# A change to a kernel

A Trainium2 kernel in raw Bass. Each change is traced through the code before it is run; then its result is given, and at the end why.

## The inputs

From the reference program:

~~~python
D_MODEL = 1024
BATCH = 1
SEQ = 256
DEPTH = 2
N_A_LAYERS = DEPTH // 2
N_B_LAYERS = DEPTH - N_A_LAYERS
D_SSM = D_MODEL
SSM_GROUP = 16
N_GROUPS = D_SSM // SSM_GROUP
STATE = 64
N_HEADS = 16
HEAD_DIM = 64
D_ATT = N_HEADS * HEAD_DIM
D_FF = 2816
CONV_W = 3
Q_BLOCK = 128
EPS = 1e-6
DT_MIN = 1e-3
DT_MAX = 1e-1
N_HEADS_A = 16
N_KV_A = 4
HEAD_DIM_A = 64
WINDOW = 128
N_HEADS_B = 8
KEY_DIM_B = 128
VAL_DIM_B = 128
CONV_K = 4
CHUNK = 64
NUM_BUCKETS = 32
MAX_DISTANCE = 128
DN_ALPHA = (2 * DEPTH) ** 0.25
DN_BETA = (8 * DEPTH) ** -0.25
LN_EPS = 1e-5
NORM_EPS = 1e-6
NEG_INF = -1e30
Q_A = N_HEADS_A * HEAD_DIM_A
KV_W = N_KV_A * HEAD_DIM_A
QK_B = N_HEADS_B * KEY_DIM_B
V_B = N_HEADS_B * VAL_DIM_B
CONV_CH = 2 * QK_B + V_B
SPLIT_SIZES = (Q_A, KV_W, KV_W, CONV_CH, N_HEADS_B, N_HEADS_B, V_B, 2 * D_MODEL)
N_IN = sum(SPLIT_SIZES)
SPLIT_POINTS = tuple(int(s) for s in np.cumsum(SPLIT_SIZES)[:-1])
_drawn_inputs = setup_inputs
def setup_inputs(seed=0):
    out = dict(first_inputs(seed))
    for name, value in second_inputs(seed + 1).items():
        if name != "x":
            out[name + "_2"] = value
    return out
def setup_inputs(seed=0):
    import zlib
    import numpy as np
    out = dict(_drawn_inputs(seed))
    spreads = {}
    factors = {'norm_mix': 5.139,
     'norm_ffn': 2.668,
     'norm_kv': 5.112,
     'norm_final': 2.723,
     'ssm_a_re': 8.0,
     'ssm_b_re': 3.231,
     'ssm_b_im': 3.204,
     'ssm_c_re': 3.255,
     'ssm_c_im': 3.207,
     'ffn_conv_b': 7.917,
     'dn_norm_g_2': 6.942,
     'sinks_2': 8.0,
     'rel_bias_2': 3.131}
    for name, (base, spread) in spreads.items():
        noise = np.random.default_rng([zlib.crc32(name.encode()), seed]).standard_normal(out[name].shape)
        drawn = base * np.exp(spread * noise) if base else spread * noise
        out[name] = __import__('jax').numpy.asarray(drawn.astype(out[name].dtype))
    for name, factor in factors.items():
        out[name] = (out[name] * factor).astype(out[name].dtype)
    return out
~~~

## The kernel

This version passes the check below. Parts that the changes do not touch are left out, as marked.

~~~python
import math
from contextlib import ExitStack
import numpy as np
import concourse.bass as bass
from concourse import mybir
F32 = mybir.dt.float32
F32R = mybir.dt.float32r
ALU = mybir.AluOpType
ACT = mybir.ActivationFunctionType
AX_X = mybir.AxisListType.X
P = 128
SEQ = 256
D = 1024
KT = D // P
TT = SEQ // P
# ... lines 16 to 23 left out
GROUPS, GH, ST = 64, 16, 64
PAIRS = GROUPS // 2
Q = 4
# ... lines 27 to 39 left out
PK, PN = 4, 512
RAW, SPL = 2, 3
# ... lines 42 to 54 left out
C_ROW = C_SID + BL
# ... lines 56 to 97 left out
def plan():
    panels, gemms = [], {}
    def add(name, w, index, ktiles, columns):
        cols = []
        for c0, c1 in columns:
            ps = []
            for k0 in range(0, ktiles, PK):
                ps.append(len(panels))
                panels.append((w, index, k0, min(PK, ktiles - k0), (c0, c1)))
            cols.append(ps)
        gemms[name] = cols
    def straight(n, start=0):
        return [(c, c + PN // 2) for c in range(start, start + n, PN)]
    def paired(n):
        return [(c, n + c) for c in range(0, n, PN // 2)]
# ... lines 113 to 115 left out
    for j in range(2):
        add(f"ssm_in{j}", "ssm_w_in", (0,), KT, straight(PN, j * PN))
    add("glu", "ssm_w_glu", (0,), KT, paired(D))
# ... lines 119 to 121 left out
    for j in range(2):
        add(f"v{j}", "kv_w", (), KT, straight(PN, D + j * PN))
    add("o", "attn_w_o", (0,), KT, straight(D))
    ffn(1, "ffn_w_up", "ffn_w_down", (1,))
    for i in range(DEPTH):
        ffn(2 + 2 * i, "ffn_w13_2", "ffn_w2_2", (i, 0))
        add(f"win{i}", "w_in_2", (i,), KT, straight(3072, 1536) + straight(1536) + straight(3072, 4624))
        for j in range(2):
            add(f"brA{i}_{j}", "w_branch_a_2", (i,), KT, straight(PN, j * PN))
# ... lines 131 to 143 left out
def build(nc, T, out):
    panels, gemms = plan()
    n_panels = len(panels)
    es = ExitStack()
    with es:
# ... lines 149 to 151 left out
        def sem(name):
            if name not in sems:
                sems[name] = es.enter_context(nc.semaphore(name))
            return sems[name]
        raw = sb("raw", [P, RAW, PK, PN])
        w_hi = sb("w_hi", [P, SPL, PK, PN], F32R)
        w_lo = sb("w_lo", [P, SPL, PK, PN], F32R)
# ... lines 159 to 171 left out
        stat = sb("stat", [P, TT, 2, 6])
        mv = sb("mv", [P, TT, 2])
# ... lines 174 to 178 left out
        def const(at, n=P):
            return cst[:, at:at + n]
# ... lines 181 to 291 left out
        hi_ready, lo_ready, panel_used = sem("hi_ready"), sem("lo_ready"), sem("panel_used")
        acc_ready = sem("acc_ready")
        acc_freed = [sem("acc_freed0"), sem("acc_freed1")]
        use, filled = {}, {}
# ... lines 296 to 309 left out
        def up_uses(name):
            nonlocal n_use
            use[name] = n_use
            for j, ps in enumerate(gemms[name]):
                pairs_at[name, j] = None if j in MERGED and j % 2 else n_use
                if pairs_at[name, j] is None:
                    turns.append((name, j))
                    continue
                for _ in range(2 if j in MERGED else 1):
                    filled[n_use] = (panel_used, ps[-1] + 1)
# ... lines 320 to 331 left out
        gemm_uses("glu")
        up_uses("up0"), gemm_uses("down0")
        spots = {}
        def turn_spot(name, k):
            spots[name] = k, 1 + sum(at == k for at, _ in spots.values())
# ... lines 337 to 355 left out
                else:
                    uses(f"decay{i}_{n - 8}", 1)
                if n >= 2:
                    uses(f"oa{i}_{n - 2}", 1)
            uses(f"decay{i}_2", 1), uses(f"decay{i}_3", 1)
            uses(f"nat{i}v", 2), uses(f"qk{i}", 4)
            for lv in range(SMALL + 1):
                for t in range(TT):
                    uses(f"Z{i}_{lv}_{t}", 1)
            uses(f"dl{i}", 7)
            gemm_uses(f"brB{i}"), gemm_uses(f"wo{i}")
            up_uses(f"up{3 + 2 * i}"), gemm_uses(f"down{3 + 2 * i}")
        def side_panel(i, n):
            j, k = SIDE + n // 2, n % 2
            ps = gemms[f"win{i}"][j]
            return j, k == len(ps) - 1, ps[k]
        def y_tiles(f, n=1):
            return A4(use["y"] + f // 4)[:, f % 4:f % 4 + n]
        def wait_filled(eng, u):
            eng.wait_ge(*filled[u])
        def freed(u):
            return acc_freed[u % 2], 1
        tsplits = {}
        def tsplit_no(name):
            if name not in tsplits:
                tsplits[name] = len(tsplits)
            return tsplits[name]
        for name in ["ffn0", "mix1", "kv", "ffn1", "final"]:
            tsplit_no(name)
        for i in range(DEPTH):
            for name in ["ln0", "delta", "mixed", "ln1"] + ["ln2"] * (i < DEPTH - 1):
                tsplit_no(f"{name}_{i}")
        norms = {n: i for i, n in enumerate(
            ["mix0", "ffn0", "mix1", "ffn1", "final"] + [f"ln{j}_{i}" for i in range(DEPTH) for j in range(3)])}
# ... lines 390 to 395 stand in the diff
            if name.startswith("ln"):
                j, i = int(name[2]), int(name[4])
                at = (i * 3 + j) * 8
                return c0[:, 48 + at:48 + at + 8], c1[:, at:at + 8]
            at = {"mix0": 0, "mix1": 8, "ffn0": 16, "ffn1": 24, "kv": 32, "final": 96}[name]
            return c0[:, at:at + 8], None
        def spot_heads(name):
            bank = turn_banks[spots[name][0]] if name in spots else acc[use[name] % 2]
            return bank[:, :].rearrange("p (h n) -> p h n", h=2)[:, :, 0:SW]
        def spot_filled(name):
            if name in spots:
                return sem(f"spot_filled{spots[name][0]}"), spots[name][1]
            return filled[use[name]]
        def spot_freed(name):
            if name in spots:
                return sem(f"spot_freed{spots[name][0]}"), spots[name][1]
            return acc_freed[use[name] % 2], use[name] // 2 + 1
        def A4(u, f=4):
            return acc[u % 2][:, :].rearrange("p (n t) -> p n t", n=f)
        def bank_parts(name, j):
            u = place(name, j)
            return [(turn_banks[half] if u is None else acc[(u + half) % 2])[:, :].rearrange("p (n s t) -> p n s t", n=2, s=2) for half in range(2)]
        def up_tiles(f, j):
            if j in MERGED:
                v = folds[:, j % 2]
            else:
                v = A4(place(f"up{f}", j))
            return v[:, 0:2], v[:, 2:4]
        def folded_no(f, j):
            return f * len(MERGED) + j - MERGED.start + 1
        def A2(u):
            return acc[u % 2][:, :].rearrange("p (t n) -> p t n", t=2)
        def A8(u):
            return acc[u % 2][:, :].rearrange("p (h m) -> p h m", h=8)
# ... lines 430 to 450 left out
        def rows_of(name):
            src = T[name]
            letters = " ".join("abcd"[:len(src.shape)])
            return src.rearrange(f"{letters} -> ({letters})").rearrange("(r c) -> r c", c=P)
        block = es.enter_context(nc.Block())
        @block.sync
        def _(sp):
# ... lines 458 to 462 left out
            def input_map():
                for r, name in enumerate(("ssm_b_re", "ssm_b_im")):
                    sp.dma_start(b_n[:, r, :, :], T[name][0].rearrange("(k a) p h -> (a p) k h", a=2)).then_inc(sem("ssm_b_in"), 16)
            def output_map():
                for r, name in enumerate(("ssm_c_re", "ssm_c_im")):
# ... lines 468 to 476 left out
            for p, (w, index, k0, kt, (c0, c1)) in enumerate(panels):
                if p >= n_panels:
                    break
                src = T[w]
                for i in index:
                    src = src[i]
                src = src[k0 * P:(k0 + kt) * P, :].rearrange("(k p) n -> p k n", p=P)
# ... lines 484 to 493 left out
                slot, half = raw[:, p % RAW, 0:kt, :], PN // 2
                if c1 == c0 + half:
                    sp.dma_start(slot, src[:, :, c0:c0 + PN]).then_inc(raw_loaded[p % RAW], 32)
                else:
                    sp.dma_start(slot[:, :, 0:half], src[:, :, c0:c0 + half]).then_inc(raw_loaded[p % RAW], 16)
                    sp.dma_start(slot[:, :, half:PN], src[:, :, c1:c1 + half]).then_inc(raw_loaded[p % RAW], 16)
            for n in range(2 * TT):
                t, c = n // 2, slice(n % 2 * PN, n % 2 * PN + PN)
# ... lines 502 to 505 left out
        def _(pool):
            step = Steps(pool, "pool_steps")
            tt = nc.gpsimd.tensor_tensor
            ts = nc.gpsimd.tensor_scalar
            def do(ins):
                step(ins)
                step.settle()
            for i, ((name, n, first),) in enumerate(COLUMN_TILES[2:], 2):
# ... lines 514 to 579 left out
        def _(act):
# ... lines 581 to 583 left out
            for i, parts in enumerate(COLUMN_TILES[:2]):
                at = 0
                for name, n in parts:
                    act.dma_start(stage[at:at + n, i, :], rows_of(name)[:n, :]).then_inc(sem("cols_in"), 16)
                    at += n
            act.dma_start(relb[:, :], T["rel_bias_2"]).then_inc(sem("buckets_in"), 16)
            act.dma_start(bsel[:, :], T["const_buckets"]).then_inc(sem("buckets_in"), 16)
            def split_hi(p):
# ... lines 592 to 597 left out
                A(w_hi[:, p % SPL, 0:kt, :], raw[:, p % RAW, 0:kt, :], ACT.Copy).then_inc(hi_ready, 1)
            def gemm(name, evacuate, after=None, columns=None, hold=False):
                for j, ps in enumerate(gemms[name][:columns]):
                    for p in ps[:-1]:
                        split_hi(p + SPL)
                    evacuate(j, place(name, j))
                    if not hold or j < len(gemms[name]) - 1:
                        split_hi(ps[-1] + SPL)
                    if after:
                        after(j, place(name, j))
            def tsplit(name, gain=None, bias=None, groups=range(4), to=xT):
                to_hi = to[:, :, 0, :]
                for g in groups:
# ... lines 611 to 613 left out
                    if gain is None:
                        A(to_hi[:, 2 * g:2 * g + 2, :], tr, ACT.Copy).then_inc(sem("xhi_ready"), 2)
                        continue
                    for k in range(2):
                        kk = 2 * g + k
                        if bias is None:
                            ins = A(to_hi[:, kk, :], tr[:, k], ACT.Copy, scale=gain[:, kk:kk + 1])
                        else:
                            ins = A(to_hi[:, kk, :], tr[:, k], ACT.Identity, scale=gain[:, kk:kk + 1], bias=bias[:, kk:kk + 1])
                        ins.then_inc(sem("xhi_ready"), 1)
            def ffn(f):
                def gate(j, u):
# ... lines 626 to 629 left out
                    if j in MERGED:
                        act.wait_ge(panel_used, gemms[f"up{f}"][j][-1] + 1)
                        for half, v in enumerate(bank_parts(f"up{f}", j)):
# ... lines 633 to 636 left out
                    if f < 2:
                        for n in range(2):
                            c = 2 * j + n
                            ins = A(h[:, n], g[:, n], ACT.Identity, scale=cols[:, 2 + f, 2 * FT + c:2 * FT + c + 1],
# ... lines 641 to 663 left out
            for i, parts in enumerate(COLUMN_TILES):
                n = sum(q[1] for q in parts)
# ... lines 666 to 677 left out
            for g in range(4):
                act.wait_ge(sem("first_turned"), g + 1)
                for k in range(2 * g, 2 * g + 2):
                    A(xf[:, k, :], trp[g][:, k % 2 * SEQ:(k % 2 + 1) * SEQ], ACT.Copy, scale=gain[:, k:k + 1]).then_inc(sem("xfull_ready"), 1)
                if g == 1:
                    act.wait_ge(sem("angle_ready"), 1)
                    A(par[:, 11, :], par[:, 4, :], ACT.Sin).then_inc(sem("trig_ready"), 1)
                    A(par[:, 6, :], par[:, 4, :], ACT.Sin, scale=0.5).then_inc(sem("trig_ready"), 1)
            def ssm_in(j):
                def evacuate(_, u):
                    wait_filled(act, u)
                    of = A4(u).rearrange("p f (c q j) -> p j f q c", c=8, q=8)
                    for at in range(Q):
                        ins = A(uT[:, 4 * j:4 * j + 4, at * NC_:at * NC_ + NC_].rearrange("p f (q c) -> p f q c", c=8), of[:, at], ACT.Copy)
                        if at < Q - 1:
# ... lines 693 to 719 left out
            for r in range(2):
# ... lines 721 to 723 left out
                for a in range(2):
                    rows = slice(a * ST, a * ST + ST)
                    step(A(CT[rows, r].rearrange("p (f k) h -> p f k h", f=8), v[rows, :, :, a, :], ACT.Copy, scale=-1.0 if r else 1.0))
# ... lines 727 to 756 left out
            def within(h):
# ... lines 758 to 761 left out
                for g in range(8):
                    A(Kbds[h % 2][:, :, :, g * GH:g * GH + GH], lags[:, 2 * h:2 * h + 2], ACT.Copy, scale=const(C_PAIR + g, 1)).then_inc(sem("Kbd_ready"), 1)
# ... lines 764 to 782 left out
            def glu(j, u):
# ... lines 784 to 786 left out
                A(hbuf[:, j % 2], A2(u)[:, :, PN // 2:PN], ACT.Sigmoid).then_inc(sem("glu_gate"), 1)
            gemm("glu", glu, columns=3)
            act.wait_ge(sem("glu_added"), 2)
            act.wait_ge(sem("first_tokens"), residuals["glu"] + 1)
            u = use["glu"] + 3
            for t in range(TT):
                if t:
                    split_hi(gemms["glu"][3][0] + SPL)
                    wait_filled(act, u)
                A(hbuf[:, 1, t], A2(u)[:, t, PN // 2:PN], ACT.Sigmoid).then_inc(sem("glu_gate"), 1)
            split_hi(gemms["glu"][3][1] + SPL)
# ... lines 798 to 800 left out
            def queries(j, u):
                wait_filled(act, u)
                A(qT[:, 4 * j:4 * j + 4, :], A4(u), ACT.Copy, scale=HD ** -0.5).then_inc(*freed(u))
# ... lines 804 to 808 left out
            def values_out(j):
                u = use[f"v{j}"]
                wait_filled(act, u)
                A(vn_[:, :, j * PN:(j + 1) * PN], A2(u), ACT.Copy).then_inc(*freed(u))
            def softplus(half):
# ... lines 814 to 817 left out
                for n in range(2 * half, 2 * half + 2):
                    step(A(spS[:, 4 * n:4 * n + 4, :], spS[:, 4 * n:4 * n + 4, :], ACT.Exp, scale=-1.0))
# ... lines 820 to 845 left out
            for i in range(DEPTH):
                ffn(2 + 2 * i)
                tsplit(f"ln0_{i}", *gain_of(f"ln0_{i}"))
                def win(j, u):
                    if j < CONV_COLS:
                        wait_filled(act, u)
                        for n in range(4):
                            c = 4 * j + n
                            A(qkT[:, c, :], A4(u)[:, n], ACT.Copy, scale=cols[:, 4 + i, 3 * CONV_T + c:3 * CONV_T + c + 1]).then_inc(sem("tap4_ready"), 1)
                    elif j < CONV_COLS + 2:
                        wait_filled(act, u)
                        c = 4 * (j - CONV_COLS)
                        A(qaT[:, c:c + 4, :], A4(u), ACT.Copy, scale=HD ** -0.5).then_inc(*freed(u))
                    else:
                        wait_filled(act, u)
                        for src in range(2):
                            for dst in range(2):
                                step(A(kaT[dst * HD:dst * HD + HD, src::2, :], A4(u)[src * HD:src * HD + HD, 0:2], ACT.Copy))
# ... lines 864 to 885 left out
                A(sm[:, 8], b[:, :, 0:8], ACT.Exp, scale=-1.0).then_inc(sem("beta_exp"), 1)
# ... lines 887 to 891 left out
                step(A(sm[:, 2], sm[:, 2], ACT.Exp, scale=-1.0))
# ... lines 893 to 911 left out
                def gate_columns(j):
                    for t in range(TT):
                        if j < SIDE + 2:
                            to = sz[:, t, (j - SIDE) * PN:(j - SIDE + 1) * PN]
                        else:
                            g, c = divmod(j - SIDE - 2, 2)
                            to = gates[:, t, g, c * PN:(c + 1) * PN]
# ... lines 919 to 929 left out
                def spread_terms():
                    wait_evacuated(act, use[f"terms{i}"])
                    for h in range(DH):
                        A(spread[:, h, :], right, ACT.Identity, scale=const(C_DATA + h, 1), bias=const(C_BLOCK + h, 1)).then_inc(sem("terms_spread"), 1)
# ... lines 934 to 1007 left out
                ffn(3 + 2 * i)
                if i < DEPTH - 1:
                    tsplit(f"ln2_{i}", *gain_of(f"ln2_{i}"))
        @block.vector
        def _(dve):
            step = Steps(dve, "dve_steps")
            V_ = nc.vector
            def do(ins):
                step(ins)
                step.settle()
            def split_lo(p):
                if p >= n_panels:
                    return
                dve.wait_ge(hi_ready, p + 1)
                kt = panels[p][3]
                V_.tensor_tensor(w_lo[:, p % SPL, 0:kt, :], raw[:, p % RAW, 0:kt, :], w_hi[:, p % SPL, 0:kt, :].bitcast(F32),
                                 ALU.subtract).then_inc(lo_ready, 1)
            late = []
            def gemm(name, evacuate, after=None, hold=0, columns=None):
                last = gemms[name][:columns][-1][-1]
                for j, ps in enumerate(gemms[name][:columns]):
                    for p in ps[:-1]:
                        if p <= last - hold:
                            split_lo(p + SPL)
                    evacuate(j, place(name, j))
                    if ps[-1] <= last - hold:
                        split_lo(ps[-1] + SPL)
                    if after:
                        after(j, place(name, j))
                late.extend(range(last - hold + 1 + SPL, last + 1 + SPL))
            def late_splits():
                for p in late:
                    split_lo(p)
                late.clear()
# ... lines 1042 to 1051 stand in the diff
                    do(V_.tensor_tensor(nrm[:, 2, one], mv[:, t, 0:1], mv[:, t, 0:1], ALU.mult))
                    V_.scalar_tensor_tensor(nrm[:, 0, one], nrm[:, 2, one], eps, mv[:, t, 1:2], ALU.add, ALU.add).then_inc(sem("var_ready"), 1)
            def norm(name, center=False, ts=range(TT)):
                for t in ts:
                    dve.wait_ge(sem("root_ready"), TT * norms[name] + t + 1)
                    for c in (slice(0, D),) if t == 0 else (slice(0, PN), slice(PN, D)):
                        if center:
                            ins = V_.tensor_scalar(xn[:, t, c], x[:, t, c], mv[:, t, 0:1], nrm[:, 3, t:t + 1], ALU.subtract, ALU.mult)
                        else:
                            ins = V_.tensor_scalar(xn[:, t, c], x[:, t, c], nrm[:, 3, t:t + 1], None, ALU.mult)
                        ins.then_inc(sem("xn_ready"), 1)
            def norm_out(name, t):
                dve.wait_ge(sem("gain_in"), 32 * (naturals[name] + 1))
                halves = (slice(0, PN), slice(PN, D))
                for c in halves:
                    step(V_.scalar_tensor_tensor(xn[:, t, c], x[:, t, c], mv[:, t, 0:1], gb[:, 0, c], ALU.subtract, ALU.mult))
                dve.wait_ge(sem("root_ready"), TT * norms[name] + t + 1)
                for n, c in enumerate(halves):
                    step.settle(1 - n)
                    V_.scalar_tensor_tensor(x[:, t, c], xn[:, t, c], nrm[:, 3, t:t + 1], gb[:, 1, c], ALU.mult, ALU.add).then_inc(sem("out_ready"), 1)
            def tsplit(name, gain=None, bias=None, groups=range(4), to=xT):
                to_hi, to_lo = to[:, :, 0, :], to[:, :, 1, :]
                for g in groups:
                    n = 4 * tsplits[name] + g
                    dve.wait_ge(sem("xhi_ready"), 2 * n + 2)
                    tr = trp[n % TRP][:, :].rearrange("p (k t) -> p k t", k=2)
                    ks = slice(2 * g, 2 * g + 2)
                    if gain is None:
                        V_.tensor_tensor(to_lo[:, ks, :], tr, to_hi[:, ks, :].bitcast(F32), ALU.subtract).then_inc(sem("xlo_ready"), 2)
                        continue
                    leading = to_hi[:, ks, :].bitcast(F32)
                    if bias is not None:
                        for k in range(2):
                            kk = 2 * g + k
                            step(V_.tensor_scalar(hbuf[:, n % 2, k], leading[:, k], bias[:, kk:kk + 1], None, ALU.subtract))
                        leading = hbuf[:, n % 2]
                    for k in range(2):
                        kk = 2 * g + k
                        if bias is not None:
                            step.settle(1 - k)
# ... lines 1092 to 1102 stand in the diff
                        if nat is not None:
                            dve.wait_ge(sem("xnat_ready"), naturals[nat] + 1)
                        add(u, j, slice(0, TT)).then_inc(*freed(u))
                        wait_evacuated(dve, u)
                        statistics(j)
                        return
                    dve.wait_ge(sem("first_tokens"), residuals[name] + 1)
                    do(add(u, j, slice(0, 1)))
                    statistics(j, 0, 1)
                    moments(0, eps, center)
                    if to:
# ... lines 1114 to 1124 stand in the diff
                        norm_out(f"ln2_{DEPTH - 1}", 1)
                return evacuate
            def turned(name, to=xT):
                tsplit(name, *gain_of(name), groups=range(2), to=to)
                split_lo(late.pop(0))
                tsplit(name, *gain_of(name), groups=range(2, 4), to=to)
                late_splits()
            def ffn(f, to, eps, center=False, scale=None, nat=None):
                def gate(j, u):
                    hn = f * 11 + j
                    h, (g, up) = hbuf[:, hn % 2], up_tiles(f, j)
                    if j in MERGED:
                        n, (gs, us) = folded_no(f, j), bank_parts(f"up{f}", j)
                        dve.wait_ge(sem("fold_copied"), 2 * n - 1)
                        V_.tensor_tensor(g, g, gs[:, :, 0], ALU.add).then_inc(sem("gate_folded"), 1)
                        dve.wait_ge(sem("fold_copied"), 2 * n)
                        ins = V_.tensor_tensor(up, up, us[:, :, 0], ALU.add)
                        if u is None:
                            ins.then_inc(sem("turn_freed"), 1)
                            dve.wait_ge(sem("turn_freed"), turns.index((f"up{f}", j)) + 1)
                        else:
                            ins.then_inc(*freed(u + 1))
                            dve.wait_ge(sem("gate_folded"), n)
                            dve.sem_inc(*freed(u))
                            wait_evacuated(dve, u + 1)
                    if f < 2:
                        for n in range(2):
                            c = 2 * j + n
                            dve.wait_ge(sem("tap_ready"), 2 * hn + 2)
                            do(V_.scalar_tensor_tensor(h[:, n, 1:], g[:, n, 0:SEQ - 1], cols[:, 2 + f, FT + c:FT + c + 1], h[:, n, 1:], ALU.mult, ALU.add))
                            V_.scalar_tensor_tensor(h[:, n, 2:], g[:, n, 0:SEQ - 2], cols[:, 2 + f, c:c + 1], h[:, n, 2:], ALU.mult, ALU.add)\
                                .then_inc(sem("conv_ready"), 1)
                    dve.wait_ge(sem("gate_ready"), hn + 1)
                    ins = V_.tensor_tensor(h, h, up, ALU.mult)
# ... lines 1159 to 1168 left out
                gemm(f"down{f}", add_to_x(f"down{f}", to, eps, center, scale, nat), hold=2)
            tt, ts, stt = V_.tensor_tensor, V_.tensor_scalar, V_.scalar_tensor_tensor
# ... lines 1171 to 1173 left out
            for t in range(TT):
                dve.wait_ge(sem(f"x_in{t}"), 16)
                statistics(0, t, t + 1)
                statistics(1, t, t + 1)
                moments(t, EPS, False)
# ... lines 1179 to 1183 left out
            do(ts(pr(6), pr(4), 1 / TWO_PI, MAGIC, ALU.mult, ALU.add))
            do(ts(pr(6), pr(6), -MAGIC, None, ALU.add))
            for part in two_pi_parts():
                do(stt(pr(4), pr(6), -part, pr(4), ALU.mult, ALU.add))
            do(ts(pr(4), pr(4), 3.1415925, -3.1415925, ALU.min, ALU.max))
# ... lines 1189 to 1192 left out
            def negated(q0, q1):
                w = W[:, q0:q1]
                do(ts(w[:, :, 1:4:2, :], bc(w[:, :, 2, :], 2, 2), -1.0, None, ALU.mult))
# ... lines 1196 to 1204 left out
            do(ts(pr(10), pr(10), 1.0, None, ALU.add))
            do(tt(W[:, A1, 0:3:2, :], par[:, 10:12, :], bc(pr(5), 1, 2), ALU.mult))
            re, im = W[:, A1, 0, :], W[:, A1, 2, :]
            step(ts(pr(3), re, -1.0, None, ALU.add))
# ... lines 1209 to 1307 left out
            def glu(j, u):
                h, xs = hbuf[:, j % 2], x[:, :, j * PN // 2:(j + 1) * PN // 2]
                if j < 3:
                    dve.wait_ge(sem("glu_gate"), j + 1)
                    V_.tensor_tensor(h, h, A2(u)[:, :, 0:PN // 2], ALU.mult).then_inc(*freed(u))
                    wait_evacuated(dve, u)
                    V_.tensor_tensor(xs, xs, h, ALU.add).then_inc(sem("glu_added"), 1)
                    if j % 2:
                        dve.wait_ge(sem("glu_added"), j + 1)
                        statistics(j // 2)
                    return
                for t in range(TT):
                    dve.wait_ge(sem("glu_gate"), j + t + 1)
                    ins = V_.tensor_tensor(h[:, t], h[:, t], A2(u)[:, t, 0:PN // 2], ALU.mult)
# ... lines 1322 to 1326 left out
                    do(V_.tensor_tensor(xs[:, t], xs[:, t], h[:, t], ALU.add))
                    statistics(1, t, t + 1)
                    moments(t, EPS, False)
                    norm("ffn0", ts=range(t, t + 1))
            gemm("glu", glu, hold=2)
# ... lines 1332 to 1379 left out
            for i in range(DEPTH):
# ... lines 1381 to 1497 left out
                def gate_a(j):
                    def evacuate(_, u):
                        wait_filled(dve, u)
                        g = gates[:, :, 0, j * PN:(j + 1) * PN]
                        dve.wait_ge(sem("gate_a_ready"), i + 1)
                        V_.tensor_tensor(g, g, A2(u), ALU.mult).then_inc(*freed(u))
# ... lines 1504 to 1545 left out
                for lv in range(1, SMALL):
# ... lines 1547 to 1556 left out
                    if lv == 2:
                        dve.wait_ge(panel_used, gemms[f"brA{i}_0"][0][-1] + 1)
                        dve.wait_ge(sem("gate_a_ready"), i + 1)
                        for t in range(TT):
                            g = gates[:, t, 0, 0:PN]
# ... lines 1562 to 1613 left out
                for t in range(TT):
# ... lines 1615 to 1618 left out
                    g = gates[:, t, 0, PN:2 * PN]
# ... lines 1620 to 1623 left out
                def gate_b(j, u):
# ... lines 1625 to 1628 left out
                    g = gates[:, :, 1, j * PN:(j + 1) * PN]
                    V_.tensor_tensor(g, g, A2(u), ALU.mult).then_inc(*freed(u))
# ... lines 1631 to 1635 left out
                    ga = gates[:, :, 0, j * PN:(j + 1) * PN]
# ... lines 1637 to 1646 left out
        def _(pe):
# ... lines 1648 to 1652 left out
            def product(out, pairs, first, last):
                (ah, al), (bh, bl) = pairs
                mm(out, ah, bh, start=first, stop=False, skip_group_check=True)
                mm(out, ah, bl, start=False, stop=False, skip_group_check=True)
                return mm(out, al, bh, start=False, stop=last, skip_group_check=True)
            def features(name, j, u, src, n0=0, n1=4, arriving=None):
                out = A4(u)
                claim(u)
                for i, p in enumerate(gemms[name][j]):
                    pe.wait_ge(lo_ready, p + 1)
                    _, _, k0, kt, _ = panels[p]
                    if arriving and j == 0:
                        for k in range(kt):
                            arriving.leading(k0 + k)
                            for w in (w_hi, w_lo):
                                for n in range(4):
                                    mm(out[:, n], w[:, p % SPL, k, n * P:n * P + P], src[0][:, k0 + k, :], start=i == k == 0 and w is w_hi and n % 2 == 0,
# ... lines 1670 to 1672 left out
                            for kk in (k - 1, k):
                                arriving.rest(k0 + kk)
                                for n in range(4):
                                    ins = mm(out[:, n], w_hi[:, p % SPL, kk, n * P:n * P + P], src[1][:, k0 + kk, :], start=False,
# ... lines 1677 to 1679 left out
                    for n in range(n0, n1):
                        for k in range(kt):
                            c = slice(n * P, n * P + P)
                            w = (w_hi[:, p % SPL, k, c], w_lo[:, p % SPL, k, c])
                            a = (src[0][:, k0 + k, :], src[1][:, k0 + k, :])
                            ins = product(out[:, n], (w, a), i == 0 and k == 0 and n % 2 == 0, i == len(gemms[name][j]) - 1 and k == kt - 1)
                    if n1 == 4:
                        ins.then_inc(panel_used, 1)
                    else:
                        values(name, j, u, src, p, i)
            def values(name, j, u, src, p, i):
                out = acc[u % 2][:, 512:1024].rearrange("p (t n) -> p t n", t=TT)
                _, _, k0, kt, _ = panels[p]
                for t in range(TT):
                    for k in range(kt):
                        tok = slice(t * P, t * P + P)
                        a = (src[0][:, k0 + k, tok], src[1][:, k0 + k, tok])
                        w = (w_hi[:, p % SPL, k, 256:512], w_lo[:, p % SPL, k, 256:512])
                        ins = product(out[:, t], (a, w), i == 0 and k == 0 and t == 0, i == len(gemms[name][j]) - 1 and k == kt - 1)
                ins.then_inc(panel_used, 1)
            def tokens(name, j, u, src, ready=None, arriving=None):
                out = A2(u)
                claim(u)
                for i, p in enumerate(gemms[name][j]):
                    pe.wait_ge(lo_ready, p + 1)
                    _, _, k0, kt, _ = panels[p]
                    if ready and j == 0:
                        ready(k0, kt)
                    last = i == len(gemms[name][j]) - 1
                    if arriving and j == 0:
                        for k in range(kt):
                            arriving.leading(k0 + k)
                            for w in (w_hi, w_lo):
                                for t in range(TT):
                                    mm(out[:, t], src[0][:, k0 + k, t * P:t * P + P], w[:, p % SPL, k, :], start=i == k == 0 and w is w_hi,
                                       stop=False, skip_group_check=True)
                            if k % 2 == 0:
                                continue
                            for kk in (k - 1, k):
                                arriving.rest(k0 + kk)
                                for t in range(TT):
                                    ins = mm(out[:, t], src[1][:, k0 + kk, t * P:t * P + P], w_hi[:, p % SPL, kk, :], start=False,
                                             stop=last and kk == kt - 1, skip_group_check=True)
                        ins.then_inc(panel_used, 1)
                        if arriving.between and i == 0:
                            arriving.between()
                        continue
                    by_tokens = name in residuals and j == len(gemms[name]) - 1
# ... lines 1728 to 1734 stand in the diff
                            tok = slice(t * P, t * P + P)
                            a = (src[0][:, k0 + k, tok], src[1][:, k0 + k, tok])
# ... lines 1737 to 1752 stand in the diff
                        ins.then_inc(sem("first_tokens"), 1)
            xs, hT = (xT_hi, xT_lo), (hT_hi, hT_lo)
            class Arriving:
                def __init__(self, name, between=None):
                    self.at, self.between = 8 * tsplits[name], between
                def leading(self, k):
                    pe.wait_ge(sem("xhi_ready"), self.at + k + 1)
                def rest(self, k):
                    pe.wait_ge(sem("xlo_ready"), self.at + k + 1)
            def stay_warm(bank, n):
                for _ in range(n):
                    mm(bank[:, 0:512], ident, cst[:, 0:512], start=True, stop=True, skip_group_check=True)
            def turn(name, src, groups=range(4)):
                for g in groups:
                    n = 4 * tsplits[name] + g
                    if n >= TRP:
                        pe.wait_ge(sem("xlo_ready"), 2 * (n - TRP + 1))
                    for k in range(2):
                        for t in range(TT):
                            ins = nc.tensor.transpose(trp[n % TRP][:, (2 * k + t) * P:(2 * k + t + 1) * P],
                                                      src[:, t, (2 * g + k) * P:(2 * g + k + 1) * P], ident)
                    ins.then_inc(sem("turned"), 1)
            def turn_norm(name):
                if name != "mix0":
                    if tsplits[name]:
                        pe.wait_ge(sem("xlo_ready"), 8 * tsplits[name])
                    stay_warm(trp[3], 2)
                for t in range(TT):
                    pe.wait_ge(sem("xn_ready"), XN * norms[name] + t + 1)
                    for g in range(4):
                        if t and g == 2:
                            pe.wait_ge(sem("xn_ready"), XN * norms[name] + XN)
                        for k in range(2):
                            ins = nc.tensor.transpose(trp[g][:, (2 * k + t) * P:(2 * k + t + 1) * P], xn[:, t, (2 * g + k) * P:(2 * g + k + 1) * P], ident)
                        if t:
                            ins.then_inc(sem("first_turned" if name == "mix0" else "turned"), 1)
            def merged(name, j):
                u = place(name, j)
                if u is None:
# ... lines 1792 to 1804 left out
                def leading(p, first, last):
                    pe.wait_ge(hi_ready, p + 1)
                    return tiles(p, w_hi, lambda k: xT[:, k], lambda tile: tile, first, last)
                def rest(p):
                    pe.wait_ge(lo_ready, p + 1)
                    return tiles(p, w_lo, lambda k: xT_hi[:, k, :], lambda tile: tile[:, 0], False, False)
                p, q = gemms[name][j]
                leading(p, True, False)
                rest(p).then_inc(panel_used, 1)
                rest(q)
                leading(q, False, True).then_inc(panel_used, 1)
            def ffn(f, xname):
                for j in range(11):
                    if j in MERGED:
                        merged(f"up{f}", j)
                    else:
                        features(f"up{f}", j, place(f"up{f}", j), xs, arriving=Arriving(xname))
# ... lines 1822 to 1836 left out
            for i, parts in enumerate(COLUMN_TILES):
                n = sum(q[1] for q in parts)
# ... lines 1839 to 1858 left out
            def turned_inputs(f):
# ... lines 1860 to 1862 left out
                for k in range(4):
                    for r in range(2):
                        at = (2 * k + r) * P
                        ins = nc.tensor.transpose(a[:, at:at + P], Bm[:, r, 4 * f + k].rearrange("p l c -> p (l c)"), ident)
# ... lines 1867 to 1924 left out
            for f in range(8):
# ... lines 1926 to 1928 left out
                at = uT[:, f, :].rearrange("p (j q c) -> p j q c", j=Q, c=8)
                pe.wait_ge(sem("Kbd_ready"), 8 * (f // 2 + 1))
                for j in range(Q):
                    ins = mm(y[:, j:Q], Kbds[f // 2 % 2][:, f % 2, j, :], at[:, 0:Q - j], start=j == 0 and f % 2 == 0, stop=False, skip_group_check=True)
                ins.then_inc(sem("within_done"), 1)
            def outputs_by_chunk(g):
# ... lines 1935 to 1938 left out
                for k in range(4):
                    for r in range(2):
                        for a in range(2):
                            for f in range(2):
                                rows, at = slice(a * ST, a * ST + ST), f * 64 + k * GH
                                ins = mm(o[f * NC_:f * NC_ + NC_, a, :, k, :], E[rows, r, 8 * g + 4 * f + k], CA[rows, g, :, r, at:at + GH],
# ... lines 1945 to 1953 left out
            def gated_inputs(q):
                u, p = use["glu"], gemms["glu"][0][q // 2]
# ... lines 1956 to 1959 left out
                for k in (2 * q, 2 * q + 1):
                    for w in (w_hi, w_lo):
                        for t in range(TT):
                            mm(A2(u)[:, t], xT_hi[:, k, t * P:t * P + P], w[:, p % SPL, k % PK, :], start=k == 0 and w is w_hi, stop=False, skip_group_check=True)
                pe.wait_ge(sem("ylo_ready"), q + 1)
                for k in (2 * q, 2 * q + 1):
                    for t in range(TT):
                        ins = mm(A2(u)[:, t], xT_lo[:, k, t * P:t * P + P], w_hi[:, p % SPL, k % PK, :], start=False, stop=k == KT - 1, skip_group_check=True)
# ... lines 1968 to 1984 left out
            for j in range(1, 4):
                tokens("glu", j, use["glu"] + j, xs)
# ... lines 1987 to 1994 left out
            for j in range(2):
                features("k", j, use["k"] + j, xs, arriving=Arriving("kv"))
# ... lines 1997 to 2018 left out
            for j in range(2):
# ... lines 2020 to 2023 left out
                tokens(f"v{j}", 0, use[f"v{j}"], xs)
# ... lines 2025 to 2038 left out
            for j in range(2):
                tokens("o", j, use["o"] + j, xs, lambda k0, kt: wait_evacuated(pe, use["oT"] + k0 // 4))
# ... lines 2041 to 2043 left out
            for i in range(DEPTH):
                ffn(2 + 2 * i, "final" if i == 0 else f"ln2_{i - 1}")
                turn_norm(f"ln0_{i}")
                def sum_squares(n):
                    g = (2, 3, 0, 1)[n]
                    pe.wait_ge(sem("squares"), 4 * i + n + 1)
                    for c in range(4):
                        at = C_ROW + P - 1 - (4 * g + c)
                        ins = mm(trp[0][:, 0:SEQ], const(at), xn[:, n % 2, c * SEQ:(c + 1) * SEQ], start=n == c == 0, stop=n == c == 3, skip_group_check=True)
                    ins.then_inc(sem("ss_summed"), 1)
                for j in range(SIDE):
                    u = use[f"win{i}"] + j
                    if j == SIDE - 1:
                        features(f"win{i}", j, u, xs, 0, 2)
                    else:
                        features(f"win{i}", j, u, xs, arriving=Arriving(f"ln0_{i}"))
# ... lines 2060 to 2064 left out
                for k in range(KT):
                    ins = product(a[0:16, 0:SEQ], ((bdw_hi[:, i, k, :], bdw_lo[:, i, k, :]), (xT_hi[:, k, :], xT_lo[:, k, :])), k == 0, k == KT - 1)
# ... lines 2067 to 2100 left out
                def beside(n):
# ... lines 2102 to 2106 left out
                    for k in range(kt):
                        for t in range(TT):
                            tok = slice(t * P, t * P + P)
                            a = (xT_hi[:, k0 + k, tok], xT_lo[:, k0 + k, tok])
                            w = (w_hi[:, p % SPL, k, :], w_lo[:, p % SPL, k, :])
                            ins = product(trp[2 + t][:, :], (a, w), k0 + k == 0, last and k == kt - 1)
# ... lines 2113 to 2149 left out
                def branch_a(half, t):
# ... lines 2151 to 2156 left out
                    tok = slice(t * P, t * P + P)
                    for k in range(kt):
                        a = (xT_hi[:, k0 + k, tok], xT_lo[:, k0 + k, tok])
                        w = (w_hi[:, p % SPL, k, :], w_lo[:, p % SPL, k, :])
                        ins = product(trp[2 + t][:, :], (a, w), k0 + k == 0, half == 1 and k == kt - 1)
                    if t:
                        ins.then_inc(panel_used, 1)
                def rows(u, src):
                    for t in range(TT):
                        a = claim(u + t)
                        for h in range(DH):
                            ins = nc.tensor.transpose(a[:, h * P:h * P + P], src[:, h, t * P:t * P + P], ident)
                        ins.then_inc(acc_ready, 1)
                def with_keys(t, half):
                    a = claim(use[f"qk{i}"] + 2 * t + half)
                    tok = slice(t * P, t * P + P)
                    for n in range(4):
                        h = 4 * half + n
                        ins = mm(a[:, n * SEQ:(n + 1) * SEQ], kh[:, h, tok], qkT[:, h:h + DH + 1:DH, tok], start=True, stop=True, skip_group_check=True)
# ... lines 2176 to 2182 left out
                def heads(u, *terms):
                    a = claim(u)
                    for h in range(DH):
                        for n, (left, right) in enumerate(terms):
# ... lines 2187 to 2198 left out
                def branch_a1(k):
# ... lines 2200 to 2202 left out
                    for t in range(TT):
                        tok = slice(t * P, t * P + P)
                        a = (xT_hi[:, k, tok], xT_lo[:, k, tok])
                        w = (w_hi[:, p % SPL, k - k0, :], w_lo[:, p % SPL, k - k0, :])
                        ins = product(trp[2 + t][:, :], (a, w), k == 0, False)
                    if k == k0 + kt - 1:
                        ins.then_inc(panel_used, 1)
                def branch_a1_end():
# ... lines 2211 to 2213 left out
                    for t in range(TT):
                        tok = slice(t * P, t * P + P)
                        for k in range(k0, k0 + kt):
                            a = (xT_hi[:, k, tok], xT_lo[:, k, tok])
                            w = (w_hi[:, p % SPL, k - k0, :], w_lo[:, p % SPL, k - k0, :])
                            ins = product(trp[2 + t][:, :], (a, w), False, k == KT - 1)
# ... lines 2220 to 2301 left out
                for j in range(2):
                    tokens(f"brB{i}", j, use[f"brB{i}"] + j, xs, arriving=Arriving(f"delta_{i}"))
# ... lines 2304 to 2307 left out
                for j in range(2):
                    tokens(f"wo{i}", j, use[f"wo{i}"] + j, xs, arriving=Arriving(f"mixed_{i}", lambda: mixed_half(1)))
# ... lines 2310 to 2328 left out
~~~

## The check

Each version is built for the chip and then run in the instruction-level simulator with its race detector on. The run must end, and the outputs must be finite and agree with the reference within bounds. A version can fail by a data race, a semaphore race, a deadlock, NaN or inf, wrong values, a read of memory that it has not written, or a refusal by the build. The simulator fills memory that was never written with NaN and refuses most reads of bytes that still belong to an earlier tile.

## Change 1, to the kernel above

~~~diff
--- before.py
+++ after.py
@@ -390,6 +390,7 @@
         naturals = {n: i for i, n in enumerate(["final"] + [f"ln{j}_{i}" for i in range(DEPTH) for j in range(3)])}
         residuals = {n: i for i, n in enumerate(
             ["glu", "down0", "o", "down1"] + [n for i in range(DEPTH) for n in (f"down{2 + 2 * i}", f"wo{i}", f"down{3 + 2 * i}")])}
+        splits = {n: i for i, n in enumerate(n for n in residuals if n != "glu")}
         shifted = {f"ln{j}_{i}": 3 * i + j for i in range(DEPTH) for j in range(3)}
         def gain_of(name):
             c0, c1 = cols[:, 0, :], cols[:, 1, :]
@@ -1042,10 +1043,14 @@
             def statistics(c, t0=0, t1=TT):
                 for t in range(t0, t1):
                     step(V_.bn_stats(stat[:, t, c, :], x[:, t, c * PN:c * PN + PN]))
-            def moments(t, eps, center):
+            def last_statistics(n):
+                at = PN + n * PN // 2
+                step(V_.bn_stats(stat[:, n, 1, :], x[:, 1, at:at + PN // 2]))
+            def moments(t, eps, center, by_columns=False):
                 one = slice(t, t + 1)
                 step.settle()
-                do(V_.bn_aggr(mv[:, t, :], stat[:, t].rearrange("p c s -> p (c s)")))
+                parts = stat[:, :, :, :].rearrange("p t c s -> p (t c s)")[:, 6:24] if by_columns else stat[:, t].rearrange("p c s -> p (c s)")
+                do(V_.bn_aggr(mv[:, t, :], parts))
                 if center:
                     V_.tensor_scalar(nrm[:, 0, one], mv[:, t, 1:2], eps, None, ALU.add).then_inc(sem("var_ready"), 1)
                 else:
@@ -1092,11 +1097,11 @@
                         V_.scalar_tensor_tensor(to_lo[:, kk, :], tr[:, k], gain[:, kk:kk + 1], leading[:, k],
                                                 ALU.mult, ALU.subtract).then_inc(sem("xlo_ready"), 1)
             def add_to_x(name, to, eps, center=False, scale=None, nat=None):
-                def add(u, j, ts):
-                    xs = x[:, ts, j * PN:j * PN + PN]
+                def add(u, j, ts, c=slice(0, PN)):
+                    xs = x[:, ts, j * PN + c.start:j * PN + c.stop]
                     if scale is None:
-                        return V_.tensor_tensor(xs, xs, A2(u)[:, ts], ALU.add)
-                    return V_.scalar_tensor_tensor(xs, xs, scale, A2(u)[:, ts], ALU.mult, ALU.add)
+                        return V_.tensor_tensor(xs, xs, A2(u)[:, ts, c], ALU.add)
+                    return V_.scalar_tensor_tensor(xs, xs, scale, A2(u)[:, ts, c], ALU.mult, ALU.add)
                 def evacuate(j, u):
                     if j < len(gemms[name]) - 1:
                         wait_filled(dve, u)
@@ -1114,11 +1119,14 @@
                         norm(to, center, range(1))
                     else:
                         norm_out(f"ln2_{DEPTH - 1}", 0)
+                    dve.wait_ge(sem("first_columns"), splits[name] + 1)
+                    do(add(u, j, slice(1, TT), slice(0, PN // 2)))
+                    last_statistics(0)
                     wait_filled(dve, u)
-                    add(u, j, slice(1, TT)).then_inc(*freed(u))
+                    add(u, j, slice(1, TT), slice(PN // 2, PN)).then_inc(*freed(u))
                     wait_evacuated(dve, u)
-                    statistics(j, 1)
-                    moments(1, eps, center)
+                    last_statistics(1)
+                    moments(1, eps, center, True)
                     if to:
                         norm(to, center, range(1, TT))
                     else:
@@ -1728,7 +1736,7 @@
                     if by_tokens and last:
                         continue
                     if by_tokens and i == len(gemms[name][j]) - 2:
-                        by_halves(gemms[name][j][i:], out, src)
+                        by_halves(name, gemms[name][j][i:], out, src)
                         continue
                     for k in range(kt):
                         for t in range(TT):
@@ -1737,16 +1745,20 @@
                             w = (w_hi[:, p % SPL, k, :], w_lo[:, p % SPL, k, :])
                             ins = product(out[:, t], (a, w), i == 0 and k == 0, last and k == kt - 1)
                     ins.then_inc(panel_used, 1)
-            def by_halves(ps, out, src):
+            def by_halves(name, ps, out, src):
                 pe.wait_ge(lo_ready, ps[-1] + 1)
                 for t in range(TT):
                     tok = slice(t * P, t * P + P)
                     for p in ps:
                         _, _, k0, kt, _ = panels[p]
-                        for k in range(kt):
-                            a = (src[0][:, k0 + k, tok], src[1][:, k0 + k, tok])
-                            w = (w_hi[:, p % SPL, k, :], w_lo[:, p % SPL, k, :])
-                            ins = product(out[:, t], (a, w), k0 == k == 0, p == ps[-1] and k == kt - 1)
+                        parts = (slice(0, PN // 2), slice(PN // 2, PN)) if t and p == ps[-1] and name in splits else (slice(0, PN),)
+                        for c in parts:
+                            for k in range(kt):
+                                a = (src[0][:, k0 + k, tok], src[1][:, k0 + k, tok])
+                                w = (w_hi[:, p % SPL, k, c], w_lo[:, p % SPL, k, c])
+                                ins = product(out[:, t, c], (a, w), k0 == k == 0, p == ps[-1] and k == kt - 1)
+                            if c is not parts[-1]:
+                                ins.then_inc(sem("first_columns"), 1)
                         if t:
                             ins.then_inc(panel_used, 1)
                     if t == 0:
~~~

### Trace

1. The hunks, in order.
- `splits`: a new index over `residuals` without "glu".
- `last_statistics(n)`: `bn_stats` of 256 columns of `x[:, 1]` into `stat[:, n, 1, :]`. `moments` gains `by_columns`, which aggregates flat entries 6:24 of `stat`.
- `add` gains a column slice `c` on `x` and on `A2(u)`.
- `evacuate`: token tile 1 is added in two column halves. The first half waits on the new semaphore `first_columns`, the second on `wait_filled`.
- `tokens` passes `name` to `by_halves`.
- `by_halves`: for t = 1 and the last panel, the matmuls are issued as two column halves of `out[:, 1]`, with `first_columns` incremented after the first.

2. Counts of `first_columns`. With DEPTH = 2, `splits` is down0 = 0, o = 1, down1 = 2, down2 = 3, wo0 = 4, down3 = 5, down4 = 6, wo1 = 7, down5 = 8.
- Each call of `by_halves` with `name in splits` increments once, when t = 1, `p == ps[-1]` and `c is not parts[-1]`. The two slices are distinct objects, so the test is true for the first only.
- Does "glu" add a count? It has `parts = (slice(0, PN),)`, so `c is parts[-1]` and nothing is incremented.
- The vector engine waits for `splits[name] + 1`: 1 for down0, 5 for wo0, 9 for down5.
- `first_tokens` uses the order of `residuals` in the same way. The PE calls for the down and `wo` products are partly left out; the printed ones follow that order.
- Does `by_halves` run for every name? It needs `i == len - 2` at the last column j = 1. The `arriving and j == 0` branch does not apply there. For "o", KT = 8 and PK = 4 give two panels, so i = 0. For down, 2816/128 = 22 k-tiles give six panels, so i = 4. One increment meets each wait.

3. `panel_used`. `ins.then_inc(panel_used, 1)` under `if t:` stays at the level of `for p in ps`. After the change `ins` is the last matmul of the second half. The `first_columns` increment sits on the last matmul of the first half, a different instruction. The count per panel is still one, and `wait_filled(dve, u)` still marks the end of all writes to `acc[u % 2]`.

4. PSUM geometry. `A2(u)` is `acc[u % 2][:, :].rearrange("p (t n) -> p t n", t=2)` and `product(out[:, t], ...)` writes PN = 512 columns. `values` addresses `acc[u % 2][:, 512:1024]`, so `acc` has 1024 fp32 columns.
- `out[:, 0]` is bytes 0 to 2047 of the tensor and `out[:, 1]` is bytes 2048 to 4095.
- The Trainium skill, page "PSUM — Partial Sum Buffer", gives a bank as 2 KiB and limits one matmul output to one bank. Since the passing code writes `out[:, t]` with one 512-column matmul, each `out[:, t]` is exactly one bank.
- Columns 0:256 (bytes 2048 to 3071) and 256:512 (bytes 3072 to 4095) of `out[:, 1]` therefore lie in the same bank, on all 128 partitions.

5. Accumulation flags. `start` is `k0 == k == 0`. For the last panel k0 is 4 ("o") or 20 (down), so neither half issues a start and no written-bits are cleared. Both halves add onto the sums of earlier panels, which wrote all 512 columns. `stop` is set at the end of each half, with `skip_group_check=True`. The shapes agree: `a` is [128, 128], `w` is [128, 256], and the output is [128, 256]. The arithmetic is unchanged.

6. The first split, down0, run by hand on both engines, with j = 1 and bank B = `out[:, 1]`.
- PE, t = 0: panels 4 and 5 go into `out[:, 0]`, then `first_tokens` is incremented.
- PE, t = 1, panel 4: whole-bank matmuls, then `panel_used`.
- PE, t = 1, panel 5 (kt = 2): six matmuls into B[0:256], `first_columns` becomes 1, then six matmuls into B[256:512], then `panel_used`.
- Between the halves the PE has no wait. The only wait in `by_halves` is `pe.wait_ge(lo_ready, ps[-1] + 1)` at the top.
- Vector: `dve.wait_ge(sem("first_columns"), 1)`, then `add(u, j, slice(1, TT), slice(0, PN // 2))`, which reads `A2(u)[:, 1:2, 0:256]` in bank B.

Is that read ordered against the PE's writes to B[256:512]? It is ordered after the first half only. The `wait_filled(dve, u)` that covers the second half now stands after this `add`. No semaphore from the vector engine holds the PE either. The read and the six writes are unordered, in one bank and all four quadrants.

The same skill page states that two engines on one bank × quadrant collide even at disjoint columns, with wrong reads and error 1004, and that PSUM must be guarded by bank, not by address. The old early read, `add(u, j, slice(0, 1))` after `first_tokens`, touches the other bank while the PE writes B, which that rule allows. The new read stays inside B. This is a PSUM bank conflict in the program's ordering, whatever the schedule. It repeats for "o" (12 matmuls per half), for wo0 and for down5.

7. Layout of `stat`, shape [P, 2, 2, 6]. The flat offsets are (t0, c0) 0:6, (t0, c1) 6:12, (t1, c0) 12:18, (t1, c1) 18:24. The range 6:24 holds:
- (t0, c1): `last_statistics(0)`, `x[:, 1, 512:768]`.
- (t1, c0): `statistics(0)` from the j = 0 evacuation, `x[:, 1, 0:512]`.
- (t1, c1): `last_statistics(1)`, `x[:, 1, 768:1024]`.

All 1024 columns of tile 1 are covered and all 18 entries are written before `bn_aggr`. The chunks are of unequal size, 256, 512 and 256. Whether `bn_aggr` weights them by count, the Trainium skill does not say. This leaves a possible error of values that cannot be settled here.

8. Hazards on the vector engine.
- `last_statistics(0)` overwrites `stat[:, 0, 1]`, last read by `do(V_.bn_aggr(...))` in `moments(0, ...)`; `do` settles it.
- The first `add` is wrapped in `do`, so `bn_stats` reads a finished `x[:, 1, 512:768]`.
- The second `add` writes `x[:, 1, 768:1024]`, disjoint from the unsettled `bn_stats`.
- `wait_evacuated(dve, u)` precedes `last_statistics(1)`, and `step.settle()` in `moments` precedes `bn_aggr`.
- `freed(u)` is on the second `add`, and the first was settled earlier, so the next claim of `acc[u % 2]` follows both reads.
- Each `add` has one PSUM input, which is legal.

9. Deadlock and resources. The PE reaches the `first_columns` increment with no wait after `lo_ready`, which it needed before the change as well. The vector wait comes later than `first_tokens`, so no cycle is added. One semaphore is new; the total cannot be formed from the printed lines. No memory is added.

10. Weighing. Counts, flags, shapes and SBUF ordering close. The conflict of step 6 is structural and is first met at down0, before the `bn_aggr` of step 7 that might give wrong values, which would show only at the final comparison. The forecast is a data race: the vector read of `A2(u)[:, 1, 0:256]` against the PE's writes to columns 256:512 of the same bank. A pass would need a detector that tracks PSUM by address only and a `bn_aggr` that weights by count.

Verdict before the run: it fails with a data race (chance of passing: 14 in 100).

### Result

The version failed with a data race.

~~~text
PsumBankConflict: PSUM bank conflict (core 0): DVE READ(acc0) and the earlier PE WRITE(acc0) both use PSUM bank 1, partitions 0-31, and nothing orders them: the earlier instruction is PE instruction #1971 and engine DVE is only synchronized with PE instructions through #1965.
Prior Instruction I-9028 :  PE Matmult out=[dt.float32@acc0_set+768:[[1024, 128], [1, 256]]] in=[dt.float32r@w_hi_set+768:[[6144, 128], [1, 256]], dt.float32r@hT_lo_set+5504:[[5632, 128], [1, 128]]] start_tensor_calc=False stop_tensor_calc=True tile_size=(128, 128) tile_position=(0, 0)  update:S[panel_used]++1
Current Instruction I-4237 : DVE TensorTensor wait:S[first_columns]>=1 out=[dt.float32@x_set+1536:[[2048, 128], [1, 256]]] in=[dt.float32@x_set+1536:[[2048, 128], [1, 256]], dt.float32@acc0_set+512:[[1024, 128], [1, 256]]] op=AluOpType.add  update:S[dve_steps]++1
~~~

## Trying a fix

Step 6 found this fault. PE #1971 is the last of its six unordered matmuls at `acc0_set+768`; DVE, synchronized through #1965, reads `acc0_set+512` in bank 1. This repair holds the PE's second half until that early `add` completes, at every name in `splits`.

~~~diff
--- before.py
+++ after.py
@@ -1121,5 +1121,6 @@
                         norm_out(f"ln2_{DEPTH - 1}", 0)
                     dve.wait_ge(sem("first_columns"), splits[name] + 1)
-                    do(add(u, j, slice(1, TT), slice(0, PN // 2)))
+                    add(u, j, slice(1, TT), slice(0, PN // 2)).then_inc(sem("columns_added"), 1)
+                    dve.wait_ge(sem("columns_added"), splits[name] + 1)
                     last_statistics(0)
                     wait_filled(dve, u)
@@ -1760,4 +1761,5 @@
                             if c is not parts[-1]:
                                 ins.then_inc(sem("first_columns"), 1)
+                                pe.wait_ge(sem("columns_added"), splits[name] + 1)
                         if t:
                             ins.then_inc(panel_used, 1)
~~~

The read now follows the first half and precedes the second, so bank 1 has one user at a time, while `last_statistics(0)` may still run beside the second half. Both new waits use the same order 1 to 9. The PE now depends on the vector engine, which needs `root_ready` for tile 0; a left-out wait on the last `panel_used` before that root would deadlock, which is unlikely. Unequal chunks in `bn_aggr` and one more semaphore remain smaller risks. Chance of passing: 80 in 100.

The patched version passed the check.

The pass confirms that the handshake ends the conflict and does not deadlock at any of the nine names; the patched version was not run on a chip. It cures the fault: `columns_added` puts the second half after the read. Given up is the overlap of that half with the early `add` and tile 0's norm. The risk named before the run, a left-out wait that closes a cycle, did not come about in the simulator. No other place needs mending.

## Why change 1 failed

The rule that decides the case is that of the Trainium skill, page "PSUM — Partial Sum Buffer": two engines must be kept apart by bank × quadrant, not by address. In the passing kernel `wait_filled(dve, u)` stood before the only `add` of token tile 1.

A chip would be harmed when the accesses overlap in time, which nothing in the changed code prevents: that page reports status 1004 and wrong reads even at disjoint columns. Whether they overlap depends on how far the vector engine lags behind with tile 0; this was not run on a chip.

The trace in hindsight. Step 6 decided it, on the bank geometry of step 4.

Steps 3, 6 and 8 rested on left-out lines: the `filled` entries of `gemm_uses`, `Steps` and `wait_evacuated`. Step 4 inferred the bank alignment from the passing code, and step 2 took 22 k-tiles from D_FF. The message bears out both: one bank for the two column halves, and an `hT_lo` row of 5632 = 22 × 256.

The doubt of step 7 on `bn_aggr` over chunks of 256, 512 and 256 columns: the patched version keeps `moments(1, eps, center, True)` and passes, so it is no fault in the simulator. On the chip it is not run.

To carry over. When a PSUM evacuation is moved earlier by splitting a matmul output into column halves, compute the bank of each half. A read released after the first half conflicts with the PE's writes to the second if both lie in one bank and quadrant and nothing orders them.
